# A change to a kernel

A Trainium2 kernel in raw Bass for eight cores. Each change is traced through the code before it is run; then its result is given, and at the end why.

## The inputs

From the reference program:

~~~python
D_MODEL = 1024
BATCH = 32
SEQ = 2048
DEPTH = 1
HEAD_DIM = 64
ROPE_THETA = 10000.0
BAND_BLOCK = 128
A_Q_HEADS = 8
A_KV_HEADS = 2
A_REP = A_Q_HEADS // A_KV_HEADS
A_WINDOW = 128
B_Q_HEADS = 8
B_KV_HEADS = 2
B_REP = B_Q_HEADS // B_KV_HEADS
CMP_BLOCK = 32
CMP_STRIDE = 16
CMP_HIDDEN = 256
SLC_BLOCK = 64
SLC_TOP_N = 16
B_WINDOW = 512
FFN_HIDDEN = ((-(-8 * D_MODEL // 3) + 255) // 256) * 256
ALPHA = (2 * DEPTH) ** 0.25
BETA = (8 * DEPTH) ** -0.25
LN_EPS = 1e-5
NEG = -1e30
BIG = 1e9
A_Q = A_Q_HEADS * HEAD_DIM
A_KV = A_KV_HEADS * HEAD_DIM
B_Q = B_Q_HEADS * HEAD_DIM
B_KV = B_KV_HEADS * HEAD_DIM
N_NSA_GATES = 3 * B_Q_HEADS
SPLIT_SIZES = (A_Q, A_KV, A_KV, B_Q, B_KV, B_KV, B_KV, B_KV, B_KV, B_KV, N_NSA_GATES, 2 * D_MODEL)
D_IN = A_Q + 2 * A_KV + B_Q + 6 * B_KV + N_NSA_GATES + 2 * D_MODEL
kernel_name = "hybrid_swa_sink_nsa_gated_deepnorm"
def setup_inputs(seed: int = 0) -> dict:
    key = jax.random.key(seed)
    ks = jax.random.split(key, 24)
    L = DEPTH
    def nrm(k, shape, scale):
        return jax.random.normal(k, shape, jnp.float32) * scale
    fan_c = CMP_BLOCK * HEAD_DIM
    return {
        "x": nrm(ks[0], (BATCH, SEQ, D_MODEL), 1.0),
        "w_in": nrm(ks[1], (L, D_MODEL, D_IN), D_MODEL ** -0.5),
        "sinks": nrm(ks[2], (L, A_Q_HEADS), 0.5),
        "cmp_pe_k": nrm(ks[3], (L, CMP_BLOCK, HEAD_DIM), 0.1),
        "cmp_w1_k": nrm(ks[4], (L, fan_c, CMP_HIDDEN), fan_c ** -0.5),
        "cmp_b1_k": nrm(ks[5], (L, CMP_HIDDEN), 0.01),
        "cmp_w2_k": nrm(ks[6], (L, CMP_HIDDEN, HEAD_DIM), CMP_HIDDEN ** -0.5),
        "cmp_pe_v": nrm(ks[7], (L, CMP_BLOCK, HEAD_DIM), 0.1),
        "cmp_w1_v": nrm(ks[8], (L, fan_c, CMP_HIDDEN), fan_c ** -0.5),
        "cmp_b1_v": nrm(ks[9], (L, CMP_HIDDEN), 0.01),
        "cmp_w2_v": nrm(ks[10], (L, CMP_HIDDEN, HEAD_DIM), CMP_HIDDEN ** -0.5),
        "w_proj_a": nrm(ks[11], (L, A_Q, D_MODEL), A_Q ** -0.5),
        "w_proj_b": nrm(ks[12], (L, B_Q, D_MODEL), B_Q ** -0.5),
        "w_out": nrm(ks[13], (L, D_MODEL, D_MODEL), BETA * D_MODEL ** -0.5),
        "ln1_g": 1.0 + nrm(ks[14], (L, D_MODEL), 0.01),
        "ln1_b": nrm(ks[15], (L, D_MODEL), 0.01),
        "w_gate": nrm(ks[16], (L, D_MODEL, FFN_HIDDEN), D_MODEL ** -0.5),
        "w_up": nrm(ks[17], (L, D_MODEL, FFN_HIDDEN), D_MODEL ** -0.5),
        "w_down": nrm(ks[18], (L, FFN_HIDDEN, D_MODEL), BETA * FFN_HIDDEN ** -0.5),
        "ln2_g": 1.0 + nrm(ks[19], (L, D_MODEL), 0.01),
        "ln2_b": nrm(ks[20], (L, D_MODEL), 0.01),
    }
~~~

## The kernel

This version passes the check below. Parts that the changes do not touch are left out, as marked.

~~~python
import numpy as np
from contextlib import ExitStack
import concourse.bass as bass
import concourse.mybir as mybir
from concourse.bass_utils import run_bass_kernel_spmd
F32 = mybir.dt.float32
BF16 = mybir.dt.bfloat16
AF = mybir.ActivationFunctionType
ALU = mybir.AluOpType
D = 1024
S = 2048
NT = 16
DH = 64
# ... lines 14 to 27 left out
def host_consts():
# ... lines 29 to 56 left out
    half = DH // 2
# ... lines 58 to 61 left out
    rope = np.stack([np.concatenate([cos] * 4, axis=0), np.concatenate([sin] * 4, axis=0)], axis=1)
# ... lines 63 to 79 left out
def host_weights(inp):
# ... lines 81 to 85 left out
    def first(name, idx):
# ... lines 87 to 96 left out
    for nm in ("qa", "qn"):
# ... lines 98 to 117 left out
    for kv in ("k", "v"):
        w1 = np.asarray(inp["cmp_w1_" + kv][0], np.float32)
# ... lines 120 to 127 left out
    for nm in ("ln1_g", "ln1_b", "ln2_g", "ln2_b"):
        out[nm] = np.ascontiguousarray(np.broadcast_to(np.asarray(inp[nm][0], np.float32)[None, :], (128, D)))
    return out
W_KC, W_VC, W_K1, W_KW, W_QA, W_QB, W_GM, W_P, W_G, W_U = 0, 1, 2, 4, 5, 9, 13, 29, 37, 59
# ... lines 132 to 175 left out
        self.handle = handle
# ... lines 177 to 179 left out
    def mark(self, *key, by=1):
        self.n += by
        self.marks[key] = self.n
        return by
    def at(self, *key):
        if self.known is None:
            return 0
        return self.known[key]
# ... lines 188 to 191 left out
    def wait_ge(self, sem, value):
        if value > self.passed.get(id(sem), 0):
            self.q.wait_ge(sem.handle, value)
            self.passed[id(sem)] = value
# ... lines 196 to 222 left out
    def __init__(self, d, item, part, parts, dur, after, place=None, block=None, ring=(6, 7)):
        self.d, self.ring = d, ring
        self.item, self.part, self.parts, self.dur = item, part, parts, dur
        self.open = set(after)
        self.place, self.block = place, block
        self.fresh, self.last_head = [], False
class Plan:
    RINGS = {"z": 2, "t": 3, "o": 4, "row": 3}
    LAG = {"pe": 0.25, "act": 0.15, "dve": 0.12, "pool": 0.12}
    def __init__(self):
        self.pe = []
        self.table = {"act": [], "dve": [], "pool": [], "sp": []}
        self.bank = {}
        self.before = {}
        self.user = [None] * 8
        self.first = [None] * 8
        self.count = {r: 0 for r in self.RINGS}
        self.t_user = []
        self.row_user = []
        self.rset, self.set_of, self.o_of, self.z_of = [], {}, {}, {}
        self.w_block = []
# ... lines 244 to 250 stand in the diff
            for g in range(2):
                self.units += block_units(c, g)
                self.bounds.append((len(self.units) + 1) // 2)
        self.pairs = [self.units[i:i + 2] for i in range(0, len(self.units), 2)]
        self.pair_of = {u: i // 2 for i, u in enumerate(self.units)}
# ... lines 256 to 258 left out
        self.block, self.d, self.ring = None, 0, (6, 7)
        self.done, self.ended = {}, {}
# ... lines 261 to 263 left out
    def task(self, eng, step, key, dur, after, rank=3, lag=None):
        self.tasks[eng].append(Task(self.d, step, key, dur, rank, self.LAG.get(eng, 0.0) if lag is None else lag, after))
# ... lines 266 to 269 left out
    def dense(self, item, dur, after=(), parts=1):
        for i in range(parts):
            self.lane["D"].append(Piece(self.d, item, i, parts, dur / parts, list(after) + [("w",) + w for w in self.blocks_of(item)]
                                        if i == 0 else (), "any", self.block, self.ring))
    def blocks_of(self, item):
        return [(j,) for j in self.w_of.get(item, [])]
    def turn(self, item, dur, after):
        self.turns.append(Piece(0, item, 0, 1, dur, after, "any"))
# ... lines 278 to 285 stand in the diff
            self.done["w", j] = 0.0
        self.w_last.append(items[-1])
        for it in items:
            self.w_of.setdefault(it, []).append(j)
    def t_slot(self, user):
        tj = self.take("t")
        self.t_user.append(user)
        if tj < 3:
            return tj, []
        b = self.t_user[tj - 3]
        return tj, [b + (1,) if b[0] == "act" else b]
    def kv(self, kv, tc):
        it = ("kv", kv, tc)
        self.dense(it, 1.75)
        self.task("act", ("kcl", kv, tc), ("kcl", kv, tc), 1.5, [("pe", it)] + ([("kcl", kv, tc - 1)] if tc else []), 1)
    def query_score(self, kinds, g, tc):
# ... lines 302 to 316 stand in the diff
        n = len(self.rset)
        self.rset.append((kind, k, tc))
        self.set_of[kind, k, tc] = n
        a, b = ("r", n, 0), ("r", n, 1)
        self.dense(a, 1.75, (), 2)
# ... lines 322 to 340 stand in the diff
        self.task("act", ("v", tt), ("v", tt), 0.75, [("pe", it)], 2)
    def comp(self, kv, hc):
        it = ("c1", kv, hc)
        self.dense(it, 1.75, [("kcl", kv, 3), ("w1", kv)])
        self.task("dve", ("cb", kv, hc), ("cb", kv, hc), 0.1, [("pe", it)], 0)
        room = [("h1", 0, hc)] if kv else []
# ... lines 347 to 358 left out
    def merge(self, c, fc):
# ... lines 360 to 362 left out
        tj, room = self.t_slot(("y", c, fc))
# ... lines 364 to 372 left out
        self.task("pool", ("y", c, fc, tj), ("y", c, fc), 1.3, [("tm", c, fc, 1)] + ([("pe", ("c2", 4 * c - 1, 1))] if c else []), 1)
    def row(self, what, tt):
        ri = self.take("row")
        self.row_user.append((what, tt))
    def row_load(self, ri):
        what, tt = self.row_user[ri]
# ... lines 379 to 384 stand in the diff
            after.append(("hst", tt))
        self.task("sp", (what, tt, ri), (what, tt) if not 24 <= ri < 27 else ("later", tt), 0.1, after, 2, 4.0)
        if 24 <= ri < 27:
            self.done[what, tt] = 0.0
        self.d = 0
    def norm(self, ln, tt, ri):
# ... lines 391 to 399 left out
    def c2(self, tt):
        ri = self.row_user.index(("xrow", tt))
# ... lines 402 to 410 left out
        it = ("htr", tt)
        self.turn(it, 0.5, [("hbf", tt)] + ([("pe", ("htr", tt - 1))] if tt else []))
        self.task("act", ("hT", tt), ("hT", tt), 1.02, [("pe", it)] + ([("hT", tt - 1)] if tt else []), 1)
    def channel(self, p, hc):
        for i in range(2):
            self.use((W_G, W_U)[i] + hc, [("gu", p, hc, tc, i) for tc in range(2)])
        tj, room = self.t_slot(("act", p, hc))
# ... lines 418 to 424 left out
    def down(self, tt):
        ri = self.row_user.index(("hrow", tt))
# ... lines 427 to 438 left out
    def attention(self):
        runs = 0
        for i, pair in enumerate(self.pairs):
            after, dur, pdur, pafter = set(), 0.0, 0.0, [("exp", i)]
# ... lines 443 to 446 left out
            for u in pair:
                kind, g, qt, kt = u
                n = self.set_of["q", {"a": g}.get(kind, 2 + g), qt // 4]
                first = {"a": max(0, qt - 1), "c": 0, "s": 0, "w": max(0, qt - 3)}[kind]
# ... lines 451 to 483 left out
    def stage(self, k, g, qt):
        kind = "a" if k == "stA" else "s"
        b = self.order_b(g, qt, 2)
        after = [("pe", ("S", self.pair_of[kind, b[0], b[1], b[1]]))] if b else []
# ... lines 488 to 493 left out
    def compressed(self, g, qt):
        b = self.order_b(g, qt, 2)
        pair = self.pair_of["c", g, qt, 0]
        after = [("pe", ("P", pair))] + ([("acc", "s") + b] if b else [])
# ... lines 498 to 523 left out
    def out_turn(self, a, g, qt, mark):
        it = ("otr", a, g, qt)
        c = qt // 4
        after = [mark]
# ... lines 528 to 533 left out
    def make(self):
# ... lines 535 to 539 left out
        for ri in range(32):
            self.row_load(ri)
        self.overlap()
        down = ("pe", ("dn", 8, 1))
        self.task("dve", ("start",), ("start",), 1.0, [("pe", ("c1", 1, 1))], 0)
        for kv in range(2):
# ... lines 546 to 552 stand in the diff
        self.prologue()
        self.ring = (6, 7)
        self.lane["D"][-1].last_head = True
        for c in range(4):
            for g in range(2):
                self.block = 2 * c + g
# ... lines 559 to 585 left out
        self.block, self.ring = 8, range(8)
# ... lines 587 to 597 left out
        for n, (kind, k, tc) in enumerate(self.rset):
# ... lines 599 to 618 left out
        self.block, self.d, self.ring = -2, -1, (0, 1, 2, 3)
# ... lines 620 to 626 left out
        for kv in range(2):
            self.use((W_KC, W_VC)[kv], [("kv", kv, tc) for tc in range(4)])
        for half in range(2):
# ... lines 630 to 640 left out
        for kv in range(2):
# ... lines 642 to 646 left out
        self.comp_out()
    def release(self, item):
        k = item[0]
# ... lines 650 to 656 stand in the diff
            return ("gx",) + item[1:]
        if k == "g":
            return ("tg",) + item[1:]
        if k == "p":
            return ("tm",) + item[1:]
        if k in ("c2", "dn"):
            return ("pre", 1 if k == "c2" else 2) + item[1:]
        if k == "htr":
            return ("hT",) + item[1:]
        if k in ("otr", "aug"):
            return ("tr", item)
        if k == "S":
            return ("exp", item[1])
        if k == "gu":
            return ("act" if item[4] else "silu",) + item[1:4]
        if item[1] == "a":
            return ("da",) + item[2:]
        if item[1] == "c":
            return ("dc",) + item[2:]
        return ("db", item[1]) + item[2:]
    def empty(self, b):
        return self.user[b] is None or self.release(self.user[b][1]) in self.done
    def claim(self, d, item, b):
        self.bank[item] = b
        if self.user[b] is None:
            self.first[b] = (d, item)
            self.before.setdefault(item, [])
        else:
            self.before.setdefault(item, []).append((self.user[b][0] - d, self.user[b][1]))
        self.user[b] = (d, item)
# ... lines 687 to 700 left out
    def choose(self, t):
        ended = ("pe", ("P", len(self.pairs) - 1)) in self.done
# ... lines 703 to 730 left out
        if p.block in (-2, -1, 8):
            return False
        at = self.now()
# ... lines 734 to 815 left out
    def push(self, eng, t, *step, d=0):
        self.table[eng].append((t, d, step))
    def finish_tables(self):
# ... lines 819 to 823 left out
        ended = self.ended
        for j in range(n):
            if j < 6:
                t, d = ended[self.w_last[j - 6]], 1
                self.push("sp", t + 0.1, "w", j, d=1)
# ... lines 829 to 842 stand in the diff
        t = ended["c2", 15, 1]
        self.push("sp", t, "wd")
# ... lines 845 to 852 stand in the diff
                if t >= T:
                    t, d = t - T, d - 1
# ... lines 855 to 859 left out
class Program:
    SEMS = [
        "p_dense", "p_score", "p_pv",
        "a_const", "a_z", "a_kc", "a_v", "a_gx", "a_gs", "a_kcmp", "a_exp", "a_tg", "a_hbf", "a_hT", "a_silu",
        "v_const", "v_step", "v_start", "v_cb", "v_gel", "v_h1", "v_t", "v_cva", "v_stage", "v_otok", "v_acc", "v_tmp",
# ... lines 865 to 871 stand in the diff
    def __init__(self, nseq, known):
        self.nseq = nseq
# ... lines 874 to 876 left out
        self.dr = {}
        for nm, shp in CONST_SPECS + WEIGHT_SPECS:
            self.dr[nm] = nc.dram_tensor(nm, list(shp), F32, kind="ExternalInput").ap()
        self.dr["x"] = nc.dram_tensor("x", [nseq, S, D], F32, kind="ExternalInput").ap()
        self.dr["xt"] = nc.dram_tensor("xt", [nseq, D, S], F32, kind="ExternalInput").ap()
        self.dr["out"] = nc.dram_tensor("out", [nseq, S, D], F32, kind="ExternalOutput").ap()
        for nm, shp in (("wblk", [N_BLK, 128, 8, 128]), ("wv", [128, 8, 408]), ("wout", [128, 8, D]), ("wd", [128, NHC, D]),
                        ("w1k", [128, 16, 256]), ("w1v", [128, 16, 256])):
            self.dr[nm + "_b"] = nc.dram_tensor(nm + "_b", shp, BF16, kind="Internal").ap()
        self.dr["h"] = nc.dram_tensor("h_rows", [nseq, S, D], F32, kind="Internal").ap()
        self.plan = Plan()
        self.begun = set()
        self.n_w = len(self.plan.w_block)
    def counts(self):
        return {name: sem.marks for name, sem in self.sems.items()}
    def at(self, name, off, shape, dt):
        return self.nc.alloc_sbuf_tensor_at(name, list(shape), dt, offset=self.base + off)
    def build(self):
        nc = self.nc
        with ExitStack() as es:
            E = es.enter_context
            self.ident = E(nc.sbuf_tensor("sb_ident", [128, 128], BF16))
            self.sel_bias = E(nc.sbuf_tensor("sb_sel_bias", [128, 8, 32], F32))
            self.cva = [E(nc.sbuf_tensor("sb_cva%d" % i, [128, 97], BF16)) for i in range(2)]
            self.w2k = E(nc.sbuf_tensor("sb_w2k", [128, 2, 64], BF16))
            self.w2v = E(nc.sbuf_tensor("sb_w2v", [128, 2, 64], BF16))
# ... lines 903 to 905 left out
            self.pet = E(nc.sbuf_tensor("sb_pet", [128, 2, 16], BF16))
# ... lines 907 to 910 left out
            self.pair = [E(nc.psum_tensor("bpair%d" % i, [128, 1024], F32)) for i in range(4)]
# ... lines 912 to 915 left out
            self.sems = {}
            for nm in names:
                self.sems[nm] = Sem(E(nc.semaphore(nm)), None if self.known is None else self.known[nm])
# ... lines 919 to 926 left out
        at = self.at
        self.xT = at("xT", M_XT, [128, 8, S], BF16)
        self.QB = [at("QB%d" % g, M_QB + 4096 * g, [128, 4, 512], BF16) for g in range(2)]
        self.Qn = [at("Qn%d" % g, M_QN + 4096 * g, [128, 4, 512], BF16) for g in range(2)]
        self.QA = [at("QA%d" % g, M_QA + 4096 * g, [128, 4, 512], BF16) for g in range(2)]
        self.kcmpV = at("kcmpV", M_KCMP, [128, 2, 16, 128], BF16)
        self.stA = [at("stA%d" % i, M_STA + 1024 * i, [128, 4, 128], BF16) for i in range(2)]
        self.stB = [at("stB%d" % i, M_STB + 3072 * i, [128, 12, 128], BF16) for i in range(2)]
# ... lines 935 to 939 left out
        self.zq = [at("zq%d" % i, M_ZQ + 1024 * i, [128, 512], BF16) for i in range(2)]
        self.ro = [at("ro%d" % i, M_O + 1024 * i, [128, 512], BF16) for i in range(4)]
        self.rope = [at("rope%d" % i, (M_ROPE0, M_ROPE1)[i], [128, 2, 512], F32) for i in range(2)]
# ... lines 943 to 949 left out
        self.wv = at("wv", M_OT + 8192, [128, 8, 408], BF16)
# ... lines 951 to 961 left out
        self.w1 = [at("w1k", M_PT - 16384, [128, 16, 256], BF16), at("w1v", M_PT - 8192, [128, 16, 256], BF16)]
# ... lines 963 to 965 left out
        for sq in range(-1, self.nseq + 1):
# ... lines 967 to 974 left out
    def tslot(self, sq, tj):
        return self.tt[self.slot(sq, tj, len(self.plan.t_user), 3)]
    def wait_t_free(self, eng, sq, tj):
        s = self.sems
        b = self.back(sq, tj, len(self.plan.t_user), 3)
        if b is None:
            return
        user = self.plan.t_user[b[1]]
        if user[0] == "ro":
            eng.wait_ge(s["g_ro"], s["g_ro"].at(b[0], user[1], user[2]))
        elif user[0] == "y":
            eng.wait_ge(s["g_y"], s["g_y"].at(b[0], user[1], user[2]))
        else:
            eng.wait_ge(s["v_act"], s["v_act"].at(b[0], user[1], user[2], 1))
    def pe_bank_free(self, pe, sq, item):
        s = self.sems
        for d, it in self.plan.before[item]:
            q = sq + d
            if not 0 <= q < self.nseq:
                continue
            k = it[0]
# ... lines 996 to 1002 stand in the diff
                pe.wait_ge(s["a_gx"], s["a_gx"].at(q, it[1], it[2]))
            elif k == "kcmp":
                pe.wait_ge(s["a_kcmp"], s["a_kcmp"].at(q))
            elif k == "cva":
# ... lines 1007 to 1035 left out
    def pool_constants(self, pool):
        s, g, dr = self.sems, self.nc.gpsimd, self.dr
        for c in range(4):
            if c < 3:
# ... lines 1040 to 1057 stand in the diff
        self.begun.add((sq, j, "pool"))
        self.wait_block_free(pool, sq, j)
        d = s["d_wc%d" % (j % 6)]
        self.nc.gpsimd.dma_start(out=self.wr[j % 6][:], in_=self.dr["wblk"][self.plan.w_block[j]]).then_inc(
            d.handle, d.mark(sq, j, by=16))
    def wait_block_free(self, eng, sq, j):
        s = self.sems
        b = self.back(sq, j, self.n_w, 6)
# ... lines 1066 to 1072 stand in the diff
        s = self.sems
        if (sq, c, "x") in self.begun:
            return
        self.begun.add((sq, c, "x"))
        if sq > 0:
            pool.wait_ge(s["p_dense"], s["p_dense"].at(sq - 1, ("gu", c // 2, NHC - 1, 1, 1)))
        src = self.dr["xt"][sq].rearrange("(k p) t -> p k t", p=128)
        d = s["d_xT%d" % c]
        self.nc.gpsimd.dma_start(out=self.xT[:, :, c * 512:(c + 1) * 512], in_=src[:, :, c * 512:(c + 1) * 512]).then_inc(
# ... lines 1082 to 1084 left out
    def pool_step(self, pool, sq, step):
        dr, s, g = self.dr, self.sems, self.nc.gpsimd
# ... lines 1087 to 1091 left out
        elif k == "w1":
            if sq == 0:
                for kv in range(2):
                    d = s["d_cast_w1" + "kv"[kv]]
                    g.dma_start(out=self.w1[kv][:], in_=dr["w1" + "kv"[kv]]).then_inc(d.handle, d.mark(sq, by=16))
        elif k == "wv":
            if sq == 0:
                g.dma_start(out=self.wv[:], in_=dr["wv"]).then_inc(s["d_cast_wv"].handle, s["d_cast_wv"].mark(sq, by=16))
        elif k == "eblk":
            if sq > 0:
                pool.wait_ge(s["p_dense"], s["p_dense"].at(sq - 1, self.last_down(sq - 1)))
            for i in range(2):
                g.dma_start(out=self.Ksl[64:96, i, :], in_=dr["eblk"]).then_inc(s["d_eblk"].handle, s["d_eblk"].mark(sq, by=16))
        elif k == "wout":
            if sq == 0:
                pool.wait_ge(s["p_dense"], s["p_dense"].at(sq, ("c1", 1, 1)))
                g.dma_start(out=self.Wout[:], in_=dr["wout"]).then_inc(
                    s["d_cast_wout"].handle, s["d_cast_wout"].mark(sq, by=16))
# ... lines 1110 to 1117 stand in the diff
                self.wait_down_region(pool, sq)
                g.dma_start(out=self.Wd[:, 2 * i:2 * i + 2, :], in_=dr["wd"][:, 2 * i:2 * i + 2, :]).then_inc(
                    s["d_cast_wd"].handle, s["d_cast_wd"].mark(sq, i, by=16))
        elif k == "ro":
# ... lines 1122 to 1124 left out
        elif k == "y":
            c, fc, tj = step[1:]
            t = self.tslot(sq, tj)
            pool.wait_ge(s["v_tm"], s["v_tm"].at(sq, c, fc, 1))
            if c > 0:
                pool.wait_ge(s["p_dense"], s["p_dense"].at(sq, ("c2", 4 * c - 1, 1)))
# ... lines 1131 to 1141 left out
    def wait_down_region(self, eng, sq):
        s = self.sems
        eng.wait_ge(s["p_dense"], s["p_dense"].at(sq, ("c2", NT - 1, 1)))
        if sq == 0:
            eng.wait_ge(s["d_store"], s["d_store"].at("wout"))
        for x in self.plan.rope_last[3]:
            eng.wait_ge(s["v_t"], s["v_t"].at(sq, *x))
    def stats(self, ln, tt):
        return self.lnst[:, 32 * (tt % 3):32 * (tt % 3) + 32]
    def pool_rotate(self, pool, sq, n, h, tj, oi):
# ... lines 1152 to 1158 stand in the diff
            pool.wait_ge(d, d.at(*b))
        if self.plan.rset[n][0] == "kw":
            pool.wait_ge(s["g_step"], s["g_step"].n)
# ... lines 1162 to 1171 left out
    def pool_branch(self, pool, sq, gr, qt, kind):
        s, g = self.sems, self.nc.gpsimd
# ... lines 1174 to 1182 left out
        if b is not None:
            pool.wait_ge(s["p_dense"], s["p_dense"].at(b[0], ("otr", "b", b[1], b[2])))
# ... lines 1185 to 1192 left out
    def sp_program(self):
        dr, s, q = self.dr, self.sems, self.nc.sync
        sp = Engine(q)
        for dst, src in ((self.sel_bias[:], "sel_bias"), (self.b1[:, 0:2], "b1k"), (self.b1[:, 2:4], "b1v"),
                         (self.esink[:], "sinks")):
            q.dma_start(out=dst, in_=dr[src]).then_inc(s["d_const_sp"].handle, s["d_const_sp"].mark("all", by=16))
        self.walk(sp, self.sp_step, self.plan.table["sp"])
# ... lines 1200 to 1206 stand in the diff
    def sp_step(self, sp, sq, step):
        dr, s, q = self.dr, self.sems, self.nc.sync
# ... lines 1209 to 1219 stand in the diff
        elif k == "ws":
            if sq == 0:
                j = step[1]
                d = s["d_ws%d" % (j % 6)]
                sp.wait_ge(s["d_wc%d" % (j % 6)], s["d_wc%d" % (j % 6)].at(sq, j))
                q.dma_start(out=dr["wblk_b"][self.plan.w_block[j]], in_=self.wr[j % 6][:]).then_inc(
# ... lines 1226 to 1229 left out
        elif k == "w1":
            kv = step[1]
            if sq > 0:
                sp.wait_ge(s["p_dense"], s["p_dense"].at(sq - 1, ("dn", 10, 1)))
                sp.wait_ge(s["d_keep_w1" + "kv"[kv]], s["d_keep_w1" + "kv"[kv]].at())
                d = s["d_w1" + "kv"[kv]]
                q.dma_start(out=self.w1[kv][:], in_=dr["w1%s_b" % "kv"[kv]]).then_inc(d.handle, d.mark(sq, by=16))
        elif k == "wv":
            if sq > 0:
                sp.wait_ge(s["p_dense"], s["p_dense"].at(sq - 1, self.last_down(sq - 1)))
                sp.wait_ge(s["d_keep_wv"], s["d_keep_wv"].at())
                q.dma_start(out=self.wv[:], in_=dr["wv_b"]).then_inc(s["d_wv"].handle, s["d_wv"].mark(sq, by=16))
        elif k == "wout":
            if sq > 0:
                sp.wait_ge(s["p_dense"], s["p_dense"].at(sq, ("c1", 1, 1)))
                sp.wait_ge(s["d_store"], s["d_store"].at("wout"))
                q.dma_start(out=self.Wout[:], in_=dr["wout_b"]).then_inc(s["d_wout"].handle, s["d_wout"].mark(sq, by=16))
        elif k == "wsout":
            if sq == 0:
                sp.wait_ge(s["d_cast_wout"], s["d_cast_wout"].at(sq))
                q.dma_start(out=dr["wout_b"], in_=self.Wout[:]).then_inc(s["d_store"].handle, s["d_store"].mark("wout", by=16))
        elif k == "wd":
            if sq > 0:
                self.wait_down_region(sp, sq)
                sp.wait_ge(s["d_store"], s["d_store"].at("wd"))
                for i in range(2):
                    q.dma_start(out=self.Wd[:, 11 * i:11 * i + 11, :], in_=dr["wd_b"][:, 11 * i:11 * i + 11, :]).then_inc(
                        s["d_wd"].handle, s["d_wd"].mark(sq, 10 * i, by=16))
        elif k == "wsd":
            if sq == 0:
                i = step[1]
                if i == 10:
                    sp.wait_ge(s["d_cast_wd"], s["d_cast_wd"].at(sq, i))
                    q.dma_start(out=dr["wd_b"], in_=self.Wd[:]).then_inc(s["d_store"].handle, s["d_store"].mark("wd", by=16))
# ... lines 1264 to 1276 left out
        elif k in ("xrow", "hrow"):
            tt, ri = step[1:]
            i = self.slot(sq, ri, 32, 3)
            b = self.back(sq, ri, 32, 3)
            if b is not None:
                what, t0 = self.plan.row_user[b[1]]
# ... lines 1283 to 1287 left out
            src = dr["x"]
            if k == "hrow":
                src = dr["h"]
# ... lines 1291 to 1293 left out
        else:
            tt, ri = step[1:]
            ln, what, dst = (1, "xrow", dr["h"]) if k == "hst" else (2, "hrow", dr["out"])
# ... lines 1297 to 1320 left out
    def sp_plain_queries(self, sp, sq, n, h, zi):
        s, q = self.sems, self.nc.sync
        kind, k, tc = self.plan.rset[n]
# ... lines 1324 to 1326 left out
        for j in range(4):
            q.dma_start(out=self.Qn[k - 2][32 * h:32 * h + 32, j, :], in_=z[32 * j:32 * j + 32, :]).then_inc(
                d.handle, d.mark(sq, zi, by=16))
        d.marks[(sq, "q", n, h)] = d.n
    def sp_rotated(self, sp, sq, n, h, oi):
        s, q = self.sems, self.nc.sync
        kind, k, tc = self.plan.rset[n]
# ... lines 1334 to 1336 left out
        if kind == "k1":
            for g in range(2):
                for dst, src in ((self.Kwa[64 + 32 * h:96 + 32 * h, g, ts_], o[32 * g:32 * g + 32, :]),
                                 (self.Ksl[32 * h:32 * h + 32, g, ts_], o[64 + 32 * g:96 + 32 * g, :])):
                    q.dma_start(out=dst, in_=src).then_inc(d.handle, d.mark(sq, oi, by=16))
        elif kind == "kw":
            for hf in range(2):
                for g in range(2):
                    q.dma_start(out=self.Kwa[32 * hf:32 * hf + 32, g, ts_], in_=o[64 * hf + 32 * g:64 * hf + 32 * g + 32, :]
                                ).then_inc(d.handle, d.mark(sq, oi, by=16))
        elif k < 2:
            self.wait_queries_read(sp, sq, "a", k, tc)
            for j in range(4):
                q.dma_start(out=self.QA[k][64 + 32 * h:96 + 32 * h, j, :], in_=o[32 * j:32 * j + 32, :]).then_inc(
                    d.handle, d.mark(sq, oi, by=16))
        else:
            self.wait_queries_read(sp, sq, "sw", k - 2, tc)
            for j in range(4):
                q.dma_start(out=self.QB[k - 2][32 * h:32 * h + 32, j, :], in_=o[32 * j:32 * j + 32, :]).then_inc(
# ... lines 1356 to 1361 left out
        item, part, parts = step
# ... lines 1363 to 1368 left out
    def pe_item(self, pe, sq, it, part, parts):
        s, t = self.sems, self.nc.tensor
# ... lines 1371 to 1373 left out
        n0, n1 = 8 * part // parts, 8 * (part + 1) // parts
        bank = self.bank[self.plan.bank[it]]
# ... lines 1376 to 1382 stand in the diff
            tc = it[2] if k == "kv" else it[1] if k == "g" else 2 * it[1] + it[3] if k == "gu" else self.plan.rset[it[1]][2]
            if k == "gu":
# ... lines 1385 to 1451 left out
        if part == parts - 1:
            i.then_inc(s["p_dense"].handle, s["p_dense"].mark(sq, it))
# ... lines 1454 to 1456 left out
    def pe_compress(self, pe, sq, kv, hc, bank):
        s, t = self.sems, self.nc.tensor
        d = s[("d_cast_w1" if sq == 0 else "d_w1") + "kv"[kv]]
        pe.wait_ge(d, d.at(sq))
        if sq == 0:
            pe.wait_ge(s["d_const_pool"], s["d_const_pool"].at("all"))
# ... lines 1463 to 1470 left out
    def pe_wait_keys(self, eng, sq, kind, kt):
        s = self.sems
        n = self.plan.set_of["kw" if kind == "w" else "k1", 0, kt // 4]
        for h in range(1 if kind == "w" else 2):
            d = s["d_o%d" % (self.plan.o_of[n, h] % 4)]
            eng.wait_ge(d, d.at(sq, "set", n, h))
# ... lines 1477 to 1482 stand in the diff
            q0 = qt % 4 * 128
            k = {"a": g, "c": 2 + g, "s": 2 + g, "w": 2 + g}[kind]
# ... lines 1485 to 1521 left out
        i.then_inc(s["p_score"].handle, s["p_score"].mark(sq, i_))
    def pe_values(self, pe, sq, i_):
        s, t = self.sems, self.nc.tensor
        pe.wait_ge(s["a_exp"], s["a_exp"].at(sq, i_))
# ... lines 1526 to 1530 left out
        for j, (kind, g, qt, kt) in enumerate(self.plan.pairs[i_]):
            first = {"a": max(0, qt - 1), "c": 0, "s": 0, "w": max(0, qt - 3)}[kind]
# ... lines 1533 to 1555 left out
    def act_step(self, act, sq, step):
# ... lines 1557 to 1609 left out
        elif k == "tg":
            c, fc, i, tj = step[1:]
# ... lines 1612 to 1615 left out
        elif k == "hbf":
            tt, ri, hi = step[1:]
# ... lines 1618 to 1629 left out
        else:
            p, hc, tc, tj = step[1:]
# ... lines 1632 to 1635 left out
    def act_compression_input(self, act, sq, kv, tc):
        s, a = self.sems, self.nc.scalar
        act.wait_ge(s["p_dense"], s["p_dense"].at(sq, ("kv", kv, tc)))
        src = self.bank[self.plan.bank["kv", kv, tc]].rearrange("p (b m q) -> p q m b", b=32, m=8, q=2)
# ... lines 1640 to 1657 left out
    def dve_run(self, dve, sq, step):
# ... lines 1659 to 1673 left out
                v.tensor_tensor(out=self.cbias[:, j:j + 1], in0=self.bank[self.plan.bank["c1", kv, hc]][:, 256:257],
                                in1=self.b1[:, j:j + 1], op=ALU.add).then_inc(s["v_cb"].handle, s["v_cb"].mark(kv, hc))
# ... lines 1676 to 1693 left out
            v.tensor_scalar(out=self.cva[g][0:127, 0:64], in0=self.bank[self.plan.bank["cva", g]][0:127, 0:64], scalar1=0.5,
                            scalar2=None, op0=ALU.mult).then_inc(s["v_cva"].handle, s["v_cva"].mark(sq, g))
        elif k in ("stA", "stB"):
# ... lines 1697 to 1707 left out
        elif k == "tm":
            c, fc, i, tj = step[1:]
            t = self.tslot(sq, tj)[:, i, :]
            dve.wait_ge(s["a_tg"], s["a_tg"].at(sq, c, fc, i))
            dve.wait_ge(s["p_dense"], s["p_dense"].at(sq, ("p", c, fc, i)))
            v.scalar_tensor_tensor(out=t, in0=t, scalar=1.0, in1=self.bank[self.plan.bank["p", c, fc, i]], op0=ALU.add,
                                   op1=ALU.mult).then_inc(s["v_tm"].handle, s["v_tm"].mark(sq, c, fc, i))
        elif k in ("pre", "pre2"):
            tt, hf, ri = step[1:]
# ... lines 1717 to 1720 left out
            dve.wait_ge(s["p_dense"], s["p_dense"].at(sq, (what, tt, hf)))
            v.scalar_tensor_tensor(out=x, in0=x, scalar=al, in1=self.bank[self.plan.bank[what, tt, hf]], op0=ALU.mult,
                                   op1=ALU.add).then_inc(s["v_pre"].handle, s["v_pre"].mark(sq, ln, tt, hf))
        elif k == "ln":
            ln, tt, ri = step[1:]
# ... lines 1726 to 1732 left out
        elif k == "norm":
            ln, tt, ri = step[1:]
# ... lines 1735 to 1739 left out
        elif k == "addb":
            ln, tt, ri = step[1:]
# ... lines 1742 to 1746 left out
        else:
            p, hc, tc, tj = step[1:]
            if (p, hc, tc) == (0, 0, 0):
                dve.wait_ge(s["g_ot"], s["g_ot"].at(sq, 1, NT - 1))
            dve.wait_ge(s["a_silu"], s["a_silu"].at(sq, p, hc, tc))
            dve.wait_ge(s["p_dense"], s["p_dense"].at(sq, ("gu", p, hc, tc, 1)))
# ... lines 1753 to 1780 stand in the diff
        b = self.before_b(sq, g, qt, 2)
        if k == "stA":
            if b is not None:
                dve.wait_ge(s["p_score"], s["p_score"].at(b[0], pl.pair_of["a", b[1], b[2], b[2]]))
            st = self.stA[qt % 2]
# ... lines 1786 to 1796 left out
        for kind, j, kt, src in (("s", 0, qt, self.Ksl), ("w", 4, qt, self.Kwa), ("w", 8, qt - 4, self.Kwa)):
# ... lines 1798 to 1803 left out
    def dve_mixer_a(self, dve, sq, g, qt):
        s, v = self.sems, self.nc.vector
# ... lines 1806 to 1814 left out
        if b is not None:
            dve.wait_ge(s["p_dense"], s["p_dense"].at(b[0], ("otr", "a", b[1], b[2])))
        v.tensor_tensor(out=self.otA[self.a_slot(sq, g, qt)][:].rearrange("p (h c) -> p h c", c=64), in0=pv[:, :, 0:64],
                        in1=rden.unsqueeze(2).to_broadcast([128, 4, 64]), op=ALU.mult).then_inc(
            s["v_otok"].handle, s["v_otok"].mark(sq, g, qt))
    def dve_compressed(self, dve, sq, g, qt):
        s, v = self.sems, self.nc.vector
# ... lines 1822 to 1903 left out
def build_program(nseq=SEQ_PER_CORE):
    first = Program(nseq, None)
# ... lines 1906 to 1927 left out
~~~

## The check

Each version is built for the chip and then run in the instruction-level simulator with its race detector on. The run must end, and the outputs must be finite and agree with the reference within bounds. A version can fail by a data race, a semaphore race, a deadlock, NaN or inf, wrong values, a read of memory that it has not written, or a refusal by the build. The simulator fills memory that was never written with NaN and refuses most reads of bytes that still belong to an earlier tile. The race detector takes semaphore waits and drains, with what follows from them, as order. Queue order serves between TensorE's matmuls and transposes, except in the row-tile case below; on another engine it does not order a compute instruction's write after an earlier compute instruction's read, whatever the distance. It also counts as data races, when nothing orders them, two engines on one PSUM bank and 32-partition quadrant, reads included; two matmuls from different row tiles of one tiling mode into one bank and quadrant; and two Pool instructions in which different Q7 cores both read or both write the same 16 partitions, the cores being counted from each operand's start partition. A wait on an engine's compute instruction covers its earlier compute instructions. Most reads of SBUF or PSUM bytes last written under another tensor's name are refused, padding included.

## Change 1, to the kernel above

~~~diff
--- before.py
+++ after.py
@@ -244,7 +244,8 @@
         self.w_of = {}
         self.w_last = []
         self.w_seen = {}
-        self.w_first = []
+        self.w_cast = []
+        self.w_store = []
         self.units = []
         self.bounds = [0]
         for c in range(4):
@@ -278,8 +279,12 @@
     def use(self, block, items):
         j = len(self.w_block)
         self.w_block.append(block)
-        self.w_first.append(block not in self.w_seen)
-        self.w_seen.setdefault(block, j)
+        uses = self.w_block.count(block)
+        early = block < W_GM
+        self.w_cast.append(uses == 1 or early and uses == 2)
+        self.w_store.append(uses == 2 if early else uses == 1)
+        if self.w_store[j]:
+            self.w_seen[block] = j
         if j >= 6:
             self.task("sp", ("w", j), ("w", j), 0.1, [("pe", self.w_last[j - 6])], 1, 3.0)
         else:
@@ -302,15 +307,12 @@
         if tc == 0:
             return []
         return [("pe", ("S", max(i for u, i in self.pair_of.items() if u[0] in kinds and u[1] == g and u[2] // 4 == tc - 1)))]
-    def half(self, n, h, after):
+    def half(self, n, h, tj):
         kind, k, tc = self.rset[n]
-        kw = kind == "kw"
-        tj, room = self.t_slot(("ro", n, h))
-        self.task("dve", ("rope", n, h, tj), ("rope", n, h), 2.1 if kw else 1.4, after + room, 2)
         oi = self.take("o")
         self.o_of[n, h] = oi
-        self.task("pool", ("ro", n, h, tj, oi), ("ro", n, h), 2.6 if kw else 1.3,
-                  [("rope", n, h)] + ([("od", oi - 4)] if oi >= 4 else []), 2)
+        self.task("pool", ("ro", n, h, tj, oi), ("ro", n, h), 2.6 if kind == "kw" else 1.3,
+                  [("rope", n, 0 if kind == "kw" else 1)] + ([("od", oi - 4)] if oi >= 4 else []), 2)
         room = self.query_score("a" if k < 2 else "sw", k % 2, tc) if kind == "q" else []
         self.task("sp", ("od", n, h, oi), ("od", oi), 0.35, [("ro", n, h)] + room, 1, 2.0)
     def rope_set(self, kind, k, tc):
@@ -322,19 +324,26 @@
         u = self.rope_use(kind, tc)
         first = [("rope table", u)]
         if kind == "kw":
-            self.half(n, 0, first + [("pe", a)])
+            tj, room = self.t_slot(("ro", n, 0))
+            self.task("dve", ("rope", n, 0, tj, tj), ("rope", n, 0), 2.1, first + room + [("pe", a)], 2)
+            self.half(n, 0, tj)
             return
         self.dense(b, 1.75, (), 2)
-        if kind == "q" and k >= 2:
+        plain = kind == "q" and k >= 2
+        if plain:
             for h in range(2):
                 zi = self.take("z")
                 self.z_of[n, h] = zi
                 self.task("act", ("zq", n, h, zi), ("zq", n, h), 0.59, [("pe", (a, b)[h])] +
                           ([("qd", zi - 2)] if zi >= 2 else []) + ([("zq", n, 0)] if h else []), 1)
                 self.task("sp", ("qd", n, h, zi), ("qd", zi), 0.35, [("zq", n, h)] + self.query_score("c", k - 2, tc), 1, 2.0)
-            first.append(("zq", n, 1))
-        self.half(n, 0, first + [("pe", b)])
-        self.half(n, 1, [("rope", n, 0)])
+        t0, room0 = self.t_slot(("ro", n, 0))
+        t1, room1 = self.t_slot(("ro", n, 1))
+        self.task("dve", ("rope", n, 0, t0, t1), ("rope", n, 0), 1.4, first + room0 + room1 +
+                  [("zq", n, 0) if plain else ("pe", a)], 2)
+        self.task("dve", ("rope", n, 1, t0, t1), ("rope", n, 1), 1.4, [("rope", n, 0), ("zq", n, 1) if plain else ("pe", b)], 2)
+        self.half(n, 0, t0)
+        self.half(n, 1, t1)
     def value(self, tt):
         it = ("v", tt)
         self.dense(it, 1.4, [("wv",)], 2)
@@ -379,6 +388,8 @@
         b = self.row_user[ri - 3]
         self.d = -1 if ri >= 27 else 0
         after = [("hst" if b[0] == "xrow" else "out", b[1])]
+        if ri < 3:
+            after.append(("pe", ("S", self.bounds[1])))
         if b[0] == "xrow":
             after.append(("hbf", b[1]))
         if what == "hrow" and self.d == 0:
@@ -546,7 +557,7 @@
             self.task("sp", ("w1", kv), ("w1", kv), 0.1, [("pe", ("dn", 10, 1))], 1, 6.0 + 5.0 * kv)
         self.task("sp", ("wv",), ("wv",), 0.1, [down], 1, 6.0)
         self.task("sp", ("rope", 1), ("rope table", 1), 0.1, [down], 1, 4.0)
-        self.task("sp", ("lnw", 1), ("lnw", 1), 0.1, [("addb", 2, 8)], 2, 4.0)
+        self.task("sp", ("lnw", 1), ("lnw", 1), 0.1, [("addb", 2, 8), ("pe", ("S", self.bounds[1]))], 2, 4.0)
         self.task("sp", ("lnw", 2), ("lnw", 2), 0.1, [("addb", 1, NT - 1)], 2, 4.0)
         self.task("pool", ("eblk",), ("eblk",), 0.6, [down], 3)
         self.block, self.ring = -1, range(8)
@@ -650,7 +661,7 @@
         if k == "kv":
             return ("kcl",) + item[1:]
         if k == "r":
-            return ("rope", item[1], 0 if self.rset[item[1]][0] == "kw" else 1)
+            return ("rope",) + item[1:]
         if k in ("v", "kcmp", "cva"):
             return item
         if k == "c1":
@@ -829,14 +840,14 @@
             else:
                 t, d = ended[self.w_last[j - 6]], 0
             self.push("pool", t + 0.3, "w", j, d=d)
-            if self.w_first[j]:
+            if self.w_store[j]:
                 self.push("sp", t + 6.0, "ws", j, d=d)
         for c in range(4):
             self.push("pool", ended["gu", c // 2, NHC - 1, 1, 1] + 0.2 + 0.1 * c, "xT", c, d=1)
         self.push("sp", max(self.done[("rope",) + x] for x in self.rope_last[2]), "rope", 0, d=1)
-        for nm in ("w1", "wv"):
-            self.push("pool", 0.1, nm)
-        t = ended["c1", 1, 1]
+        for nm, t in (("w1", ended["r", 3, 0] - 0.2), ("wv", ended["kv", 0, 0]), ("masks", ended["kv", 0, 1])):
+            self.push("pool", t, nm)
+        t = ended["S", self.bounds[1]]
         self.push("sp", t, "wout")
         self.push("pool", t, "wout")
         self.push("sp", t + 20.0, "wsout")
@@ -845,8 +856,8 @@
         for i in range(11):
             self.push("pool", t + 12.0 * i / 2, "wd", i)
             self.push("sp", t + 12.0 * i / 2 + 9.0, "wsd", i)
-        for i, nm in enumerate(("w1k", "w1v", "wv")):
-            self.push("pool", ended["dn", 2 + 2 * i, 0], "keep", nm)
+        for i, nm in enumerate(("w1k", "w1v", "wv", W_KC, W_VC)):
+            self.push("pool", ended["dn", 2 + i, 0], "keep", nm)
         for eng, rows in self.table.items():
             out = []
             for i, (t, d, step) in enumerate(rows):
@@ -865,7 +876,7 @@
         "v_tr", "v_selb", "v_tm", "v_pre", "v_ln", "v_nrm", "v_row", "v_act",
         "g_step", "g_ro", "g_acc", "g_ot", "g_y", "g_std",
         "d_const_sp", "d_const_pool", "d_w1k", "d_w1v", "d_wv", "d_wout", "d_wd", "d_eblk", "d_ln", "d_store",
-        "d_keep_w1k", "d_keep_w1v", "d_keep_wv",
+        "d_keep_w1k", "d_keep_w1v", "d_keep_wv", "d_keep_kc", "d_keep_vc", "d_mask",
         "d_cast_w1k", "d_cast_w1v", "d_cast_wv", "d_cast_wout", "d_cast_wd",
     ]
     SLOTS = {"d_xT": 4, "d_wr": 6, "d_wc": 6, "d_ws": 6, "d_rope": 2, "d_z": 2, "d_o": 4, "d_ld": 3, "d_st": 3}
@@ -996,7 +1007,7 @@
             if k == "kv":
                 pe.wait_ge(s["a_kc"], s["a_kc"].at(q, it[1], it[2]))
             elif k == "r":
-                pe.wait_ge(s["v_t"], s["v_t"].at(q, it[1], 0 if self.plan.rset[it[1]][0] == "kw" else 1))
+                pe.wait_ge(s["v_t"], s["v_t"].at(q, it[1], it[2]))
             elif k == "v":
                 pe.wait_ge(s["a_v"], s["a_v"].at(q, it[1]))
             elif k == "c1":
@@ -1040,18 +1051,22 @@
                 self.pool_block(pool, 0, 2 * c)
                 self.pool_block(pool, 0, 2 * c + 1)
             self.pool_input(pool, 0, c)
+        for dst, src in ((self.ident[:], "ident"), (self.w2k[:], "w2k"), (self.w2v[:], "w2v"), (self.pet[:, 0, :], "petk"),
+                         (self.pet[:, 1, :], "petv")):
+            g.dma_start(out=dst, in_=dr[src]).then_inc(s["d_const_pool"].handle, s["d_const_pool"].mark("all", by=16))
         g.memset(self.mhalf[:], -0.5).then_inc(s["g_step"].handle, s["g_step"].mark())
+    def pool_masks(self, pool):
+        s, g, dr = self.sems, self.nc.gpsimd, self.dr
         pool.wait_ge(s["v_const"], s["v_const"].at("all"))
-        for dst, src in ((self.ident[:], "ident"), (self.w2k[:], "w2k"), (self.w2v[:], "w2v"), (self.pet[:, 0, :], "petk"),
-                         (self.pet[:, 1, :], "petv"), (self.stA[0][0:64], "maska"), (self.stA[1][0:64], "maska"),
-                         (self.stB[0][64:128], "maskb"), (self.stB[1][64:128], "maskb"), (self.kcmpV[64:128, 0], "maskc"),
-                         (self.kcmpV[64:128, 1], "maskc"), (self.QA[0][0:64], "pick64"), (self.QA[1][0:64], "pick64"),
-                         (self.QB[0][96:128], "pick32"), (self.QB[1][96:128], "pick32"), (self.Qn[0][64:128], "pick16"),
-                         (self.Qn[1][64:128], "pick16"), (self.cva[0][:, 64:97], "ovaug"), (self.cva[1][:, 64:97], "ovaug")):
-            g.dma_start(out=dst, in_=dr[src]).then_inc(s["d_const_pool"].handle, s["d_const_pool"].mark("all", by=16))
+        for dst, src in ((self.QA[0][0:64], "pick64"), (self.stA[0][0:64], "maska"), (self.stA[1][0:64], "maska"),
+                         (self.kcmpV[64:128, 0], "maskc"), (self.Qn[0][64:128], "pick16"), (self.cva[0][:, 64:97], "ovaug"),
+                         (self.cva[1][:, 64:97], "ovaug"), (self.stB[0][64:128], "maskb"), (self.stB[1][64:128], "maskb"),
+                         (self.QB[0][96:128], "pick32"), (self.QA[1][0:64], "pick64"), (self.kcmpV[64:128, 1], "maskc"),
+                         (self.Qn[1][64:128], "pick16"), (self.QB[1][96:128], "pick32")):
+            g.dma_start(out=dst, in_=dr[src]).then_inc(s["d_mask"].handle, s["d_mask"].mark("all", by=16))
     def pool_block(self, pool, sq, j):
         s = self.sems
-        if sq > 0 or not self.plan.w_first[j]:
+        if sq > 0 or not self.plan.w_cast[j]:
             return
         if (sq, j, "pool") in self.begun:
             return
@@ -1066,7 +1081,7 @@
         if b is None:
             return
         eng.wait_ge(s["p_dense"], s["p_dense"].at(b[0], self.plan.w_last[b[1]]))
-        if b[0] == 0 and self.plan.w_first[b[1]]:
+        if b[0] == 0 and self.plan.w_store[b[1]]:
             d = s["d_ws%d" % (b[1] % 6)]
             eng.wait_ge(d, d.at(b[0], b[1]))
     def pool_input(self, pool, sq, c):
@@ -1110,8 +1125,15 @@
         elif k == "keep":
             if sq == 0:
                 nm = step[1]
-                d = s["d_keep_" + nm]
-                g.dma_start(out=dr[nm + "_b"], in_=dr[nm]).then_inc(d.handle, d.mark(by=16))
+                if nm in (W_KC, W_VC):
+                    d = s[("d_keep_kc", "d_keep_vc")[nm]]
+                    g.dma_start(out=dr["wblk_b"][nm], in_=dr["wblk"][nm]).then_inc(d.handle, d.mark(by=16))
+                else:
+                    d = s["d_keep_" + nm]
+                    g.dma_start(out=dr[nm + "_b"], in_=dr[nm]).then_inc(d.handle, d.mark(by=16))
+        elif k == "masks":
+            if sq == 0:
+                self.pool_masks(pool)
         elif k == "wd":
             if sq == 0:
                 i = step[1]
@@ -1152,7 +1174,7 @@
         s, g = self.sems, self.nc.gpsimd
         t = self.tslot(sq, tj)
         o = self.ro[oi % 4]
-        pool.wait_ge(s["v_t"], s["v_t"].at(sq, n, h))
+        pool.wait_ge(s["v_t"], s["v_t"].at(sq, n, 0 if self.plan.rset[n][0] == "kw" else 1))
         b = self.back(sq, oi, 44, 4)
         if b is not None:
             d = s["d_o%d" % (oi % 4)]
@@ -1200,7 +1222,7 @@
         for i in range(3):
             sp.wait_ge(s["d_st%d" % i], s["d_st%d" % i].at("out", i))
         sp.wait_ge(s["d_store"], s["d_store"].at("wd"))
-        for nm in ("w1k", "w1v", "wv"):
+        for nm in ("w1k", "w1v", "wv", "kc", "vc"):
             sp.wait_ge(s["d_keep_" + nm], s["d_keep_" + nm].at())
         for i in range(6):
             sp.wait_ge(s["d_ws%d" % i], s["d_ws%d" % i].at("last"))
@@ -1209,11 +1231,15 @@
         k = step[0]
         if k == "w":
             j = step[1]
-            if sq > 0 or not self.plan.w_first[j]:
+            if sq > 0 or not self.plan.w_cast[j]:
                 self.wait_block_free(sp, sq, j)
                 blk = self.plan.w_block[j]
-                j0 = self.plan.w_seen[blk]
-                sp.wait_ge(s["d_ws%d" % (j0 % 6)], s["d_ws%d" % (j0 % 6)].at(0, j0))
+                if blk in (W_KC, W_VC):
+                    d = s[("d_keep_kc", "d_keep_vc")[blk]]
+                    sp.wait_ge(d, d.at())
+                else:
+                    j0 = self.plan.w_seen[blk]
+                    sp.wait_ge(s["d_ws%d" % (j0 % 6)], s["d_ws%d" % (j0 % 6)].at(0, j0))
                 i = self.slot(sq, j, self.n_w, 6)
                 d = s["d_wr%d" % i]
                 q.dma_start(out=self.wr[i][:], in_=dr["wblk_b"][blk]).then_inc(d.handle, d.mark(sq, j, by=16))
@@ -1376,7 +1402,7 @@
         w = []
         for j in self.plan.w_of.get(it, []):
             i = self.slot(sq, j, self.n_w, 6)
-            d = s["d_wc%d" % i] if sq == 0 and self.plan.w_first[j] else s["d_wr%d" % i]
+            d = s["d_wc%d" % i] if sq == 0 and self.plan.w_cast[j] else s["d_wr%d" % i]
             pe.wait_ge(d, d.at(sq, j))
             w.append(self.wr[i])
         if k in ("kv", "r", "g", "gu"):
@@ -1477,6 +1503,8 @@
     def pe_scores(self, pe, sq, i_):
         s, t = self.sems, self.nc.tensor
         self.pe_bank_free(pe, sq, ("S", i_))
+        if sq == 0 and i_ == 0:
+            pe.wait_ge(s["d_mask"], s["d_mask"].at("all"))
         for j, (kind, g, qt, kt) in enumerate(self.plan.pairs[i_]):
             sb = self.bank[2 * (i_ % 2) + j]
             sh = sb.rearrange("p (h c) -> p h c", c=128)
@@ -1753,28 +1781,35 @@
             v.tensor_tensor(out=self.actv[:, 4 * tc:4 * tc + 4, hc, :], in0=self.tslot(sq, tj)[:, tc, :].rearrange("p (a b) -> p a b", b=128),
                             in1=self.bank[self.plan.bank["gu", p, hc, tc, 1]].rearrange("p (a b) -> p a b", b=128), op=ALU.mult).then_inc(
                 s["v_act"].handle, s["v_act"].mark(sq, p, hc, tc))
-    def dve_rope(self, dve, sq, n, h, tj):
+    def dve_rope(self, dve, sq, n, h, t0, t1):
         s, v = self.sems, self.nc.vector
         kind, k, tc = self.plan.rset[n]
-        t = self.tslot(sq, tj)
         u = self.plan.rope_use(kind, tc)
         tab = self.rope[u % 2]
-        a = self.bank[self.plan.bank["r", n, 0]]
-        dve.wait_ge(s["d_rope%d" % (u % 2)], s["d_rope%d" % (u % 2)].at(sq, u))
-        self.wait_t_free(dve, sq, tj)
-        dve.wait_ge(s["p_dense"], s["p_dense"].at(sq, ("r", n, 0 if kind == "kw" else 1)))
+        a = self.bank[self.plan.bank["r", n, h]]
+        if h == 0:
+            dve.wait_ge(s["d_rope%d" % (u % 2)], s["d_rope%d" % (u % 2)].at(sq, u))
+            self.wait_t_free(dve, sq, t0)
+            if kind != "kw":
+                self.wait_t_free(dve, sq, t1)
+        dve.wait_ge(s["p_dense"], s["p_dense"].at(sq, ("r", n, h)))
+        if kind == "q" and k >= 2:
+            dve.wait_ge(s["a_z"], s["a_z"].at(sq, n, h))
+        x, y = self.tslot(sq, t0), self.tslot(sq, t1)
         if kind == "kw":
-            v.tensor_tensor(out=t[:, 0, :], in0=a, in1=tab[:, 0, :], op=ALU.mult)
-            v.tensor_tensor(out=t[0:64, 1, :], in0=a[64:128, :], in1=tab[64:128, 1, :], op=ALU.mult)
-            v.tensor_tensor(out=t[64:128, 1, :], in0=a[0:64, :], in1=tab[0:64, 1, :], op=ALU.mult).then_inc(
+            v.tensor_tensor(out=x[:, 0, :], in0=a, in1=tab[:, 0, :], op=ALU.mult)
+            v.tensor_tensor(out=x[0:64, 1, :], in0=a[64:128, :], in1=tab[64:128, 1, :], op=ALU.mult)
+            v.tensor_tensor(out=x[64:128, 1, :], in0=a[0:64, :], in1=tab[0:64, 1, :], op=ALU.mult).then_inc(
                 s["v_t"].handle, s["v_t"].mark(sq, n, h))
             return
-        b = self.bank[self.plan.bank["r", n, 1]]
-        if kind == "q" and k >= 2:
-            dve.wait_ge(s["a_z"], s["a_z"].at(sq, n, 1))
-        v.tensor_tensor(out=t[:, 0, :], in0=a if h == 0 else b, in1=tab[:, 0, :], op=ALU.mult)
-        v.tensor_tensor(out=t[:, 1, :], in0=b if h == 0 else a, in1=tab[:, 1, :], op=ALU.mult).then_inc(
-            s["v_t"].handle, s["v_t"].mark(sq, n, h))
+        if h == 0:
+            v.tensor_tensor(out=x[:, 0, :], in0=a, in1=tab[:, 0, :], op=ALU.mult)
+            v.tensor_tensor(out=y[:, 1, :], in0=a, in1=tab[:, 1, :], op=ALU.mult).then_inc(
+                s["v_t"].handle, s["v_t"].mark(sq, n, 0))
+            return
+        v.tensor_tensor(out=x[:, 1, :], in0=a, in1=tab[:, 1, :], op=ALU.mult)
+        v.tensor_tensor(out=y[:, 0, :], in0=a, in1=tab[:, 0, :], op=ALU.mult).then_inc(
+            s["v_t"].handle, s["v_t"].mark(sq, n, 1))
     def dve_stage(self, dve, sq, k, g, qt):
         s, v = self.sems, self.nc.vector
         pl = self.plan
~~~

### Trace

1. The hunks, in order.
- `Plan.__init__`/`use`: `w_first` becomes `w_cast` and `w_store`. Blocks below `W_GM` = 13 are cast on their first two uses and stored on the second; others are cast and stored once.
- `half`, `rope_set`: both t slots are taken up front, and rope halves run per source bank.
- `row_load`, `lnw`: extra dependencies for the timetable only.
- `release`, `pe_bank_free`: a bank "r" is freed by its own half.
- `finish_tables`: new times for `w1`, `wv`, `wout`; new steps `masks` and two `keep`s.
- Semaphores `d_keep_kc`, `d_keep_vc`, `d_mask`.
- `pool_constants` is split; `pool_masks` is new.
- `pool_block`, `wait_block_free`, `sp_step`, `pe_item` follow the new flags.
- `pool_rotate` waits for the second half; `pe_scores` waits for masks; `dve_rope` is rewritten.

2. Weight flags. `W_KC` = 0 and `W_VC` = 1 appear in one printed `use` each, with all four `tc` items. Then `uses` = 1, so cast is true, store is false, and `w_seen` has no entry. Does a later sequence look up a missing key? `sp_step` branches on `blk in (W_KC, W_VC)` and waits for `d_keep_kc` or `d_keep_vc`. The `keep` step copies `dr["wblk"][nm]` to `dr["wblk_b"][nm]` with one increment of 16, and `d.at()` uses the empty key that `mark(by=16)` writes. That closes.

3. Blocks 2 to 12. Trip one: cast, no store. Trip two: cast, store, `w_seen[block]` = j. Trip three: the load waits for `d_ws` of that j, which is smaller than its own. A block used only once would raise KeyError for sequence 1. The other uses are left out; that cannot be settled here.

4. Slot reuse in the ring of six. For an unstored cast j, block j+6 waits for `p_dense` at `w_last[j]`, and the PE had waited for `d_wc` in `pe_item`, so the cast has landed. For a stored one, `if b[0] == 0 and self.plan.w_store[b[1]]` adds the `d_ws` wait. The store itself waits for `d_wc`. A single increment is in flight per semaphore, as the Trainium skill asks when it says two in-flight DMAs sharing a semaphore can satisfy a wait early. `pe_item` selects `d_wc` by the same `w_cast`. No gap.

5. Rope data. Set n with t0, t1: half 0 writes `x[:, 0]` = a·cos and `y[:, 1]` = a·sin. Half 1 writes `x[:, 1]` = b·sin and `y[:, 0]` = b·cos. The old code gave half 0 (a·cos, b·sin) and half 1 (b·cos, a·sin). The four values land in the same places.

6. Does Pool read t0 before half 1 fills it? `pool_rotate` waits for `v_t` at `(sq, n, 1)`, and for kw at `(n, 0)`. A wait on that last DVE instruction covers the earlier ones. Tile t1 is written already in half 0, and half 0 waits with `wait_t_free` on both slots. With three slots, t1's previous user is tj−3, never the same set, so there is no self-wait.

7. Bank release. Bank a is now free at `v_t(n, 0)`. For plain queries ScalarE also reads bank a in `zq`. Half h waits for `a_z(sq, n, h)` before its reads, so `v_t(n, h)` implies the ScalarE copy is complete, and the ScalarE and VectorE reads of one bank are ordered. This matters because the Trainium skill names two readers of one PSUM bank and quadrant as a collision. Half 1 of a set uses only bank b. A kw item is `("r", n, 0)`, so `it[2]` = 0 meets its only mark.

8. Operands. Each product has one PSUM input and one SBUF table, with the kw quadrant moves kept as before. `rope` steps now carry four values; the dispatch in `dve_run` is left out, and a starred call would fit.

9. Rope table lifetime. `d_rope` is waited for at half 0, and half 1 follows on the same queue. Reload waits use `rope_last`, whose entries are left out; `v_t(n, 1)`, or `v_t(n, 0)` for kw, still marks the last read of a set.

10. Masks. Fourteen DMAs add 224 to `d_mask`. Readers are scores (`stA`, `stB`, `kcmpV`, `QA`, `QB`, `Qn`) and values (`cva`). The PE waits for all 224 at pair 0 of sequence 0, ahead of every later PE read. Apart from the VectorE constants behind `v_const`, other writers use other bytes: `QA` rows 64 up, `Qn` rows 0 to 63, `cva` columns 0 to 63. The old list had nineteen entries; five stay and fourteen move, so none is lost.

11. The `v_const` wait moved with them. The five DMAs left behind write `ident`, `w2k`, `w2v` and `pet`. `pe_compress` waits for `d_const_pool` at 80 in sequence 0. Were any of these cleared by the VectorE constants, the DMA would now be unordered after them. Those clears are left out, so this is a residual exposure and not a finding.

12. Could the later Pool steps deadlock? `masks` waits only for `v_const`. It sits at `ended["kv", 0, 1]`, and the PE needs it first at score 0. `w1` sits near `r` 3 and is needed by `c1`, which follows `kcl`. `wv` sits after `kv` 0 0 and is needed by values; the prologue's order is left out, but Pool work before it would have to depend on a PE item behind a value item. `wout` waits for `c1 1 1`, earlier than its new place. `keep` has no waits, so SP's wait for it ends once Pool reaches it.

13. End of program: SP waits for the two new `keep`s as well. `row_load` and `lnw` changes only delay timetable rows; their real waits stay.

14. Forecast. Every changed printed access has a line that orders it. The riskiest is early reuse of bank a, closed by `dve.wait_ge(s["a_z"], s["a_z"].at(sq, n, h))` before the read that marks `v_t`. What remains is the relocated `v_const` wait (a possible race) and queue order for `wv` (a possible deadlock), neither shown. A pass is the likelier result.

Verdict before the run: it passes the check (chance of passing: 71 in 100).

### Result

The version passed the check.

## Why change 1 passed

A near version failed with a data race:

~~~text
PsumBankConflict: PSUM bank conflict (core 0): DVE READ(bpair2) and the earlier Activation READ(bpair2) both use PSUM bank 4, partitions 0-31, and nothing orders them: the earlier instruction is Activation instruction #2 and engine DVE is only synchronized with Activation instructions through #1.
Prior Instruction I-39503 : ACT TensorCopy out=[dt.bfloat16@zq0_71_set:[[512, 128], [1, 512]]] in=[dt.float32@bpair2_set:[[1024, 128], [1, 512]]]  update:S[a_z]++1
Current Instruction I-44943 : DVE TensorTensor out=[dt.float32@t0_68_set:[[1024, 128], [1, 512]]] in=[dt.float32@bpair2_set:[[1024, 128], [1, 512]], dt.float32@rope0_77_set:[[1024, 128], [1, 512]]] op=AluOpType.mult 
~~~

From that version to this one (the hunks that bear on the fault; one other is left out):

~~~diff
--- before.py
+++ after.py
@@ -330,5 +330,6 @@
             return
         self.dense(b, 1.75, (), 2)
-        if kind == "q" and k >= 2:
+        plain = kind == "q" and k >= 2
+        if plain:
             for h in range(2):
                 zi = self.take("z")
@@ -339,6 +340,7 @@
         t0, room0 = self.t_slot(("ro", n, 0))
         t1, room1 = self.t_slot(("ro", n, 1))
-        self.task("dve", ("rope", n, 0, t0, t1), ("rope", n, 0), 1.4, first + room0 + room1 + [("pe", a)], 2)
-        self.task("dve", ("rope", n, 1, t0, t1), ("rope", n, 1), 1.4, [("rope", n, 0), ("pe", b)], 2)
+        self.task("dve", ("rope", n, 0, t0, t1), ("rope", n, 0), 1.4, first + room0 + room1 +
+                  [("zq", n, 0) if plain else ("pe", a)], 2)
+        self.task("dve", ("rope", n, 1, t0, t1), ("rope", n, 1), 1.4, [("rope", n, 0), ("zq", n, 1) if plain else ("pe", b)], 2)
         self.half(n, 0, t0)
         self.half(n, 1, t1)
@@ -685,12 +687,5 @@
         return ("db", item[1]) + item[2:]
     def empty(self, b):
-        if self.user[b] is None:
-            return True
-        item = self.user[b][1]
-        if item[0] == "r" and self.plain(item[1]) and ("zq",) + item[1:] not in self.done:
-            return False
-        return self.release(item) in self.done
-    def plain(self, n):
-        return self.rset[n][0] == "q" and self.rset[n][1] >= 2
+        return self.user[b] is None or self.release(self.user[b][1]) in self.done
     def claim(self, d, item, b):
         self.bank[item] = b
@@ -1014,6 +1009,4 @@
             elif k == "r":
                 pe.wait_ge(s["v_t"], s["v_t"].at(q, it[1], it[2]))
-                if self.plan.plain(it[1]):
-                    pe.wait_ge(s["a_z"], s["a_z"].at(q, it[1], it[2]))
             elif k == "v":
                 pe.wait_ge(s["a_v"], s["a_v"].at(q, it[1]))
@@ -1801,4 +1794,6 @@
                 self.wait_t_free(dve, sq, t1)
         dve.wait_ge(s["p_dense"], s["p_dense"].at(sq, ("r", n, h)))
+        if kind == "q" and k >= 2:
+            dve.wait_ge(s["a_z"], s["a_z"].at(sq, n, h))
         x, y = self.tslot(sq, t0), self.tslot(sq, t1)
         if kind == "kw":
~~~

The riskiest spot is the PSUM bank of a plain query set, which two engines read: ScalarE copies it out in `zq`, and VectorE multiplies it by the rope table. The change moves VectorE's first read of bank a from after both `zq` copies to after the copy of bank a alone; without a wait for that copy it could come as early as that half's matmul. The line that keeps it right is `dve.wait_ge(s["a_z"], s["a_z"].at(sq, n, h))`, under `if kind == "q" and k >= 2:`, before the two products.

The near version lacks exactly that wait. Its message names the pair: ScalarE's TensorCopy from `bpair2` into `zq0`, which increments `a_z`, and VectorE's TensorTensor from `bpair2` into `t0`. Both read bank 4, partitions 0-31. The near version put an `a_z` wait on TensorE in `pe_bank_free` instead; that guards the bank's reuse but does not order the two readers. The deciding rule is in the message and in the Trainium skill's PSUM page, which counts two engines reading one bank and quadrant as a collision. With the wait on VectorE, `v_t(n, h)` also implies that the copy is finished, so TensorE needs no wait of its own. The kernel before the change was protected by waiting for `a_z` at `(sq, n, 1)` before either product.

On a chip. No chip run of this version is shown, and a pass in the simulator leaves that open.

The trace in hindsight. The forecast was right. Step 7 decided it: it names the ScalarE copy as the second reader and the wait that orders it. Steps 3, 8, 9, 11 and 12 leaned on left-out lines: the other uses of the early blocks, the dispatch in `dve_run`, `rope_last`, the clears behind `v_const`, and the prologue's order. The pass settles these for the checker: no block lookup failed, no constant's DMA raced a clear, and the delayed `masks`, `w1` and `wv` steps caused no deadlock.

To carry over. When a change lets one engine read a PSUM bank earlier, look for every other engine that reads the same bank and check that a wait orders the two readers themselves, since a wait on the bank's next writer does not.
